# A change to a kernel

A Trainium2 kernel in raw Bass. Each change is traced through the code before it is run; then its result is given, and at the end why.

## The inputs

From the reference program:

~~~python
D_MODEL = 2048
BATCH = 1
SEQ = 256
DEPTH = 1
CONV_WIDTH = D_MODEL // 2
CONV_KERNEL = 31
SSM_WIDTH = D_MODEL // 2
SSM_GROUP = 16
SSM_GROUPS = SSM_WIDTH // SSM_GROUP
SSM_STATE = 64
N_BRANCHES = 2
IN_WIDTH = 2 * CONV_WIDTH + SSM_WIDTH + N_BRANCHES * D_MODEL
PEER_HEADS = 8
PEER_KEYS = 128
PEER_EXPERTS = PEER_KEYS * PEER_KEYS
PEER_QDIM = 256
PEER_HALF = PEER_QDIM // 2
PEER_TOPK = 16
PEER_TOKEN_BLOCK = 128
RMS_EPS = 1e-6
LN_EPS = 1e-5
DT_MIN = 1e-3
DT_MAX = 1e-1
DEPTH_2 = 2
CHUNK = 64
N_MIXERS = 2
EPS = 1e-6
A_HEADS = 16
A_HEAD_DIM = 128
A_INNER = A_HEADS * A_HEAD_DIM
CONV_K = 4
B_HEADS = 16
B_HEAD_DIM = 128
B_INNER = B_HEADS * B_HEAD_DIM
LEFT_CHUNKS = 8
BAND = (LEFT_CHUNKS + 1) * CHUNK
REL_CLIP = 256
_drawn_inputs = setup_inputs
def setup_inputs(seed=0):
    out = dict(first_inputs(seed))
    for name, value in second_inputs(seed + 1).items():
        if name != "x":
            out[name + "_2"] = value
    return out
def setup_inputs(seed=0):
    import zlib
    import numpy as np
    out = dict(_drawn_inputs(seed))
    spreads = {}
    factors = {'b_gate': 6.134,
     'conv_ln_b': 4.147,
     'ssm_a_re': 8.0,
     'ssm_b_re': 2.775,
     'ssm_b_im': 2.827,
     'ssm_c_re': 2.778,
     'ssm_c_im': 2.892,
     'norm_w_2': 3.129,
     'a_out_norm_w_2': 5.368,
     'b_q_norm_w_2': 8.0,
     'b_k_norm_w_2': 8.0}
    for name, (base, spread) in spreads.items():
        noise = np.random.default_rng([zlib.crc32(name.encode()), seed]).standard_normal(out[name].shape)
        drawn = base * np.exp(spread * noise) if base else spread * noise
        out[name] = __import__('jax').numpy.asarray(drawn.astype(out[name].dtype))
    for name, factor in factors.items():
        out[name] = (out[name] * factor).astype(out[name].dtype)
    return out
~~~

## The kernel

This version passes the check below. Parts that the changes do not touch are left out, as marked.

~~~python
from contextlib import ExitStack
import concourse.bass as bass
import concourse.mybir as mybir
import numpy as np
from concourse.alu_op_type import AluOpType as ALU
F32 = mybir.dt.float32
F32R = mybir.dt.float32r
U32 = mybir.dt.uint32
ACT = mybir.ActivationFunctionType
AX_X = mybir.AxisListType.X
P = 128
KB = 256
# ... lines 13 to 18 left out
def param_columns():
    at, cols = 0, {}
# ... lines 21 to 24 left out
        cols[name] = (at, n)
# ... lines 26 to 35 left out
    def add(name, start, n, k=2048):
# ... lines 37 to 75 left out
PLAN, FIRST = weight_plan()
NBLOCK = len(PLAN)
# ... lines 78 to 80 left out
def running(counts):
    out, total = [], 0
    for n in counts:
        total += n
        out.append(total)
# ... lines 86 to 97 stand in the diff
    global EMPTIED
    PAIR[stage] = len(EMPTIED)
# ... lines 100 to 110 left out
FREED = [EMPTIED[:i + 1].count(e) for i, e in enumerate(EMPTIED)]
LN_AFTER = 3
# ... lines 113 to 119 stand in the diff
            elif j == 4 and c - LN_AFTER in (1, 2):
                steps.append(("ln", 0, 2 * (c - LN_AFTER) - 1))
    steps += [("ssm", 8, j) for j in (4, 6, 8)]
    taps = [("conv", c, j) for c in range(PE_CHANNELS, 8, 2) for j in range(6)]
    due = {}
    for i, (n, s) in enumerate((n, s) for n in range(FIRST["glu"], FIRST["val"]) for s in (7, 15)):
        ready = taps and n >= FIRST["glu"] + 4 * (taps[0][1] // 2 + 1)
# ... lines 127 to 152 left out
def plan_cores(events, n_steps):
# ... lines 154 to 158 left out
        core = flight[state["turn"] % len(flight)]
# ... lines 160 to 181 left out
    half_steps, split = halves(), set()
    def call():
        mine = [x for x in next(half_steps, []) if x]
        split.update(x[1] for x in mine if x[0] == "half")
# ... lines 186 to 207 left out
def plan_delta():
    due, forced = {}, {}
    flight, ready, gated, done, split = [], [], [], set(), []
# ... lines 211 to 223 left out
        core = flight[turn % len(flight)]
# ... lines 225 to 277 left out
        self.engine, self.sem, self.n = engine, semaphore, 0
    def wrote(self, instruction):
        instruction.then_inc(self.sem, 1)
        self.n += 1
    def settle(self, but=0):
        self.engine.wait_ge(self.sem, self.n - but)
def build(nc, x, consts, params, weights, bcT, keysT, u_tab, v_tab, a_small, rel_rev, out):
    D, T, NCH = 2048, 256, 16
    TAPS, TAPS_A = 31, 4
# ... lines 287 to 293 left out
    NSLOT, NSLOT_A, NHI, BLOCK = 5, 4, 3, 2048
# ... lines 295 to 297 left out
    def sem(name):
        return ctx.enter_context(nc.semaphore(name))
    ps = ctx.enter_context(nc.psum_tensor("ps", [P, 8, 512], F32))
# ... lines 301 to 310 left out
    def at(kb, *shape, dtype=F32):
        n = int(np.prod(shape))
        if dtype == F32:
            base, size = (0, LOW) if kb < LOW else (LOW, 206 - LOW)
        else:
            base, size = kb, n / KB
        first = int((kb - base) * KB)
        assert first + n <= size * KB, (kb, shape)
        v = place(base, size, dtype)[:, first:first + n]
        if len(shape) == 1:
            return v
        names = "abcd"[:len(shape)]
        sizes = {k: s for k, s in zip(names[1:], shape[1:])}
        return v.rearrange(f"p ({' '.join(names)}) -> p {' '.join(names)}", **sizes)
    def rat(kb, *shape):
        return at(kb, *shape, dtype=F32R)
# ... lines 327 to 332 left out
    def Pm(name, k=0, n=1):
        a = PCOL[name][0] + k
        return par[:, a:a + n]
    ident, ones, upto = C("ident"), C("ones"), C("upto")
    def slot(n):
        return n % NSLOT_A if n < N_A else (n - N_A) % NSLOT
    def loads(n):
        if n < N_A:
            return n // NSLOT_A + 1
        return (n - N_A) // NSLOT + 1 + (N_A // NSLOT_A if slot(n) < NSLOT_A else 0)
    def w_raw(n):
        return at(8 * slot(n), BLOCK)
    def w_lo(n):
        return rat(8 * slot(n), BLOCK)
    def w_hi(n):
# ... lines 348 to 354 stand in the diff
    squares_at = [at(128, NCH, T), at(177, NCH, T), at(145, NCH, T)]
    uT = at(96, 8, T)
    glu = at(104, 8, T + TAPS - 1)
    conv_hi, conv_lo, conv = rat(185, 8, T), rat(113, 8, T), at(113, 8, T)
# ... lines 359 to 362 left out
    co = at(181, 10, NJ)
# ... lines 364 to 374 stand in the diff
    side, sg = at(169, 2, 2, T), at(173, 2, 2, T)
# ... lines 376 to 394 left out
    route = [at(191 + t / 2, NSEL) for t in range(2)]
# ... lines 396 to 401 stand in the diff
    raw = [at(146, 2, T + 3), at(148.25, 2, T + 3)]
# ... lines 403 to 417 left out
    w_loaded = [sem(f"w_loaded{i}") for i in range(NSLOT)]
# ... lines 419 to 424 left out
    act_wrote, dve_wrote, pool_wrote = sem("act_wrote"), sem("dve_wrote"), sem("pool_wrote")
    w_hi_done, w_lo_dve, w_lo_pool = sem("w_hi_done"), sem("w_lo_dve"), sem("w_lo_pool")
    gemm_done, acc_free_act, acc_free_dve = sem("gemm_done"), sem("acc_free_act"), sem("acc_free_dve")
    xT_transposed = sem("xT_transposed")
    squared, ssq_done, root_done = sem("squared"), sem("ssq_done"), sem("root_done")
    h_scaled, h_hi_done = sem("h_scaled"), sem("h_hi_done")
    h_lo_dve, h_lo_pool = sem("h_lo_dve"), sem("h_lo_pool")
    coef_act, coef_dve = sem("coef_act"), sem("coef_dve")
    conv_tapped, conv_hi_done, conv_lo_done = sem("conv_tapped"), sem("conv_hi_done"), sem("conv_lo_done")
# ... lines 434 to 440 stand in the diff
    expert_done, gate_neg, gate_exp, route_done = sem("expert_done"), sem("gate_neg"), sem("gate_exp"), sem("route_done")
# ... lines 442 to 445 left out
    tile_r2, tile_scaled, tile_hi = sem("tile_r2"), sem("tile_scaled"), sem("tile_hi")
    tile_lo_dve, tile_lo_pool = sem("tile_lo_dve"), sem("tile_lo_pool")
# ... lines 448 to 466 left out
    te, ve, se, ge, sy = nc.tensor, nc.vector, nc.scalar, nc.gpsimd, nc.sync
# ... lines 468 to 548 left out
    def tensor_program():
        def mm(out_, lhsT, rhs, start=True, stop=True):
            return te.matmul(out_, lhsT, rhs, start=start, stop=stop, skip_group_check=True)
        def passes(out_, w, x_, start, stop):
            mm(out_, w[0], x_[0], start, False)
            mm(out_, w[0], x_[1], False, False)
            return mm(out_, w[1], x_[0], False, stop)
# ... lines 556 to 563 left out
        def block(n):
            if LO_DVE[n]:
                te.wait_ge(w_lo_dve, LO_DVE[n])
            if LO_POOL[n]:
                te.wait_ge(w_lo_pool, LO_POOL[n])
            width = PLAN[n][3]
            return tuple(v.rearrange("p (k n) -> p k n", n=width) for v in (w_hi(n), w_lo(n)))
# ... lines 571 to 581 stand in the diff
                        acc = acc_bank(pair)
# ... lines 583 to 590 stand in the diff
                            last.then_inc(gemm_done, 1)
                        if tick is not None:
                            tick(m, c * kn + k)
                    f += 1
                    if f % 2 == 0:
                        if after_pair is not None:
                            after_pair(f // 2 - 1)
                        pair += 1
            return pair
        def sum_squares(r, i):
            te.wait_ge(squared, 8 * r + i + 1)
            for half in range(2):
                c = 2 * i + half
                last = mm(ps[:, 3, 0:T], ones, squares_at[r][:, c, :], c == 0, c == NCH - 1)
            if i == 7:
                last.then_inc(ssq_done, 1)
# ... lines 607 to 618 stand in the diff
                te.wait_ge(x_loaded[i // 4], 16)
            acc_free(i)
            acc = acc_bank(i)
            for half in range(2):
                c = 2 * i + half
                for t in range(2):
                    last = te.transpose(acc[:, half, t * P:(t + 1) * P], x_tok[:, t, c * P:(c + 1) * P], ident)
            last.then_inc(xT_transposed, 1)
            if i:
# ... lines 628 to 638 stand in the diff
                te.wait_ge(y_added, LN_AFTER + 1)
# ... lines 640 to 649 left out
        def inputs(c):
# ... lines 651 to 655 left out
                te.wait_ge(acc_free_act, FREED[PAIR["u"] + 3])
                for plane in range(2):
                    for i in range(4):
                        rows = slice(32 * i, 32 * i + 32)
                        last = mm(bank4[:, plane, i, :], bT[rows, plane, :], uT[rows, c, :])
                last.then_inc(bu_done, 1)
        def outputs(c):
                if c in (LN_AFTER, LN_AFTER + 1):
                    te.wait_ge(ln_act, 1 if c == LN_AFTER else 3)
                if c:
                    te.wait_ge(y_added, c)
# ... lines 667 to 678 stand in the diff
                convolution_mean(j)
            elif kind == "ssm":
                ssm(c, j)
        def branch_tick(n, s):
# ... lines 683 to 687 left out
        def convolution(i):
            acc_free(PAIR["taps", i])
            te.wait_ge(acc_free_dve, FREED[PAIR["glu", i]])
            acc = acc_bank(PAIR["taps", i])
            for half in range(2):
                c = 2 * i + half
                for k in range(TAPS):
# ... lines 695 to 697 left out
                    last = mm(acc[:, half, :], dw_diag[:, b % 2, k % 8, :], glu[:, c, k:k + T], k == 0, k == TAPS - 1)
# ... lines 699 to 708 stand in the diff
        def z_ready(k):
# ... lines 710 to 722 left out
        linear(FIRST["w_out"], PAIR["w_out"], 16, 16, (merged_hi, merged_lo), merged_ready, add_x,
               after_pair=squares_behind(1))
# ... lines 725 to 747 left out
        def finish_tile(t, j):
            if j < 4:
                pair = PAIR["tile"] + 4 * t + j
                te.wait_ge(peer_copied, 4 * t + j + 1)
                acc_free(pair)
                for i in range(4):
                    c = 4 * j + i
                    last = te.transpose(ps[:, pair % 3, i * P:(i + 1) * P], peer_tok[:, t, c * P:(c + 1) * P], ident)
                last.then_inc(tile_turned, 1)
            elif j == 4:
                sums = ps[:, 3, 0:2 * P].rearrange("p (a n) -> p a n", a=2)
                te.wait_ge(scores_copied, 16)
                if t:
                    te.wait_ge(tile_r2, t)
                for c in range(NCH):
                    te.wait_ge(tile_sq, 4 * t + c // 4 + 1)
                    last = mm(sums, ones, tile_squares[t][:, :, c, :], c == 0, c == NCH - 1)
                last.then_inc(tile_ssq, 1)
        def peer_step(kind, t, h, j):
# ... lines 767 to 770 left out
            else:
                finish_tile(t, j)
# ... lines 773 to 779 stand in the diff
                peer_step(*step)
# ... lines 781 to 795 left out
        for j in range(13):
# ... lines 797 to 806 stand in the diff
            for k in range(NCH):
                last = passes(ps[0:32, 4, 0:T], (small_hi[:, k, :], small_lo[:, k, :]),
# ... lines 809 to 824 left out
        def delta_step(p, j):
# ... lines 826 to 901 left out
            elif j == 28:
                te.wait_ge(c_vc[p % 2], 4 * (p // 2) + 3)
                te.wait_ge(o_sq, p + 1)
                mm(ps[:, b1, :], ones, d.sqb[:, 0:2, :]).then_inc(o_sum, 1)
# ... lines 906 to 909 left out
        def delta_tick(n, s):
            if (n, s) == (FIRST["a_in"] + 2, 7):
                decay_turn()
            forced_steps(DELTA_DUE.get((n, s), ()), delta_step)
# ... lines 914 to 920 stand in the diff
            elif (p, part) == (0, 1):
# ... lines 922 to 960 left out
        def attention_step(p, j):
# ... lines 962 to 983 left out
            elif j == 7:
# ... lines 985 to 987 left out
                te.wait_ge(acc_free_act, b_ready(p, "v"))
# ... lines 989 to 995 left out
        def attention_tick(n, s):
# ... lines 997 to 999 left out
        n = FIRST["b_in"]
# ... lines 1001 to 1007 stand in the diff
                for half in range(2):
                    w = block(n + half)
# ... lines 1010 to 1047 left out
    def scalar_program():
        link = Link(se, act_wrote)
        def split(n, j):
            if j == 0:
                se.wait_ge(w_loaded[slot(n)], 16 * loads(n))
                if n >= NHI:
# ... lines 1054 to 1061 stand in the diff
                for c in range(BLOCK // kn // P):
                    for k in range(kn):
                        split_tick(m, c * kn + k)
                        if tick is not None:
                            tick(m, c * kn + k)
                    f += 1
                    if f % 2 == 0:
                        if evacuate is not None:
                            se.wait_ge(gemm_done, DONE_AT[m])
                            evacuate(f // 2 - 1, acc_bank(pair), pair)
                        pair += 1
            return pair
        def square(r, i):
            cs = slice(2 * i, 2 * i + 2)
            se.activation(squares_at[r][:, cs], xT[:, cs], ACT.Square).then_inc(squared, 1)
        def rms(r):
# ... lines 1078 to 1087 stand in the diff
                se.wait_ge(cw_done, c - 1)
# ... lines 1089 to 1097 left out
            square(0, i)
# ... lines 1099 to 1107 stand in the diff
        linear(FIRST["u"], PAIR["u"], 8, 16, evac_u)
        se.activation(dt_, Pm("log_dt", 0, NJ), ACT.Exp).then_inc(coef_act, 1)
# ... lines 1110 to 1113 left out
        se.activation(c_, th, ACT.Sin, scale=0.5).then_inc(coef_act, 1)
        def layer_norm(j):
            if j == 0:
                se.wait_ge(ln_summed, 1)
                se.activation(mean, ps[:, 3, 0:T], ACT.Copy, scale=1.0 / 1024).then_inc(ln_act, 1)
# ... lines 1119 to 1141 left out
        def branch_tick(n, s):
# ... lines 1143 to 1157 left out
        def taps_done_by_products(i):
# ... lines 1159 to 1167 left out
            last.then_inc(acc_free_act, 1)
        def evac_gates(first):
            def evac(i, acc, pair):
                f = first + 2 * i
                se.activation(gates[:, f, :], acc[:, 0, :], ACT.Sigmoid, bias=Pm("b_gate", f))
# ... lines 1173 to 1179 stand in the diff
            linear(n, PAIR["glu", q], 2, 16, None, branch_tick)
            linear(n + 2, PAIR["glu", q] + 1, 2, 16, evac_glu(q), branch_tick)
# ... lines 1182 to 1189 left out
        for h in range(2):
            cs = slice(4 * h, 4 * h + 4)
            se.activation(z_hi[:, cs], z_f32[:, cs], ACT.Copy).then_inc(z_hi_done, 1)
# ... lines 1193 to 1203 left out
        n, pair = FIRST["val"], PAIR["val"]
# ... lines 1205 to 1232 left out
        def finish_tile(t, j):
            cols = slice(t * P, (t + 1) * P)
            squares = tile_squares[t]
            sums = ps[:, 3, 0:2 * P].rearrange("p (a n) -> p a n", a=2)
            if j < 4:
                se.wait_ge(acc_free_dve, FREED[PAIR["tile"] + 4 * t + j])
                cs = slice(4 * j, 4 * j + 4)
                se.activation(squares[:, 0, cs, :], xT[:, cs, cols], ACT.Square)
                for c in range(4 * j, 4 * j + 4):
                    last = se.activation(squares[:, 1, c, :], xT[:, c, cols], ACT.Square, scale=Pm("norm_final", c))
                last.then_inc(tile_sq, 1)
            elif j == 4:
                se.wait_ge(tile_ssq, t + 1)
                se.activation(squares[:, 0, 0, :], sums[:, 0, :], ACT.Sqrt, scale=1.0 / D,
                              bias=Pm("eps_rms")).then_inc(tile_root, 1)
# ... lines 1248 to 1258 stand in the diff
            elif kind == "tokens":
# ... lines 1260 to 1262 left out
        def route_tick(n, s):
# ... lines 1264 to 1285 left out
        for n in range(NGROUP):
# ... lines 1287 to 1295 left out
            if g == NGROUP // 2 - 1:
                if t == 0:
                    se.wait_ge(scores_done, 16)
                for b in range(4):
# ... lines 1300 to 1303 left out
                    se.activation(peer_tok[:, t, 512 * b:512 * (b + 1)], ps[:, 4 + b, :],
                                  ACT.Copy).then_inc(peer_copied, 1)
# ... lines 1306 to 1316 stand in the diff
                se.wait_ge(ab_added, 1)
# ... lines 1318 to 1322 left out
                se.activation(neg_a, Pm("a_log", 0, NH), ACT.Exp).then_inc(decay_act, 1)
# ... lines 1324 to 1389 left out
        def half_step(done, last_block, p):
            cs = slice(2 * p, 2 * p + 2)
# ... lines 1392 to 1402 left out
        def delta_tick(n, s):
# ... lines 1404 to 1409 left out
        n, pair = FIRST["a_in"], PAIR["a_in"]
# ... lines 1411 to 1460 left out
        def attention_tick(n, s):
# ... lines 1462 to 1488 left out
        for m, (g, kq) in enumerate(OUT_ORDER):
            n = FIRST["b_out"] + m
            attention_steps(ATTN_FORCED["out", n])
            for t in range(2):
# ... lines 1493 to 1496 left out
                if kq == 3:
# ... lines 1498 to 1501 left out
                    se.activation(y[i % 4], ps[:, ((0, 1), (2, 7))[g % 2][t], :], ACT.Copy).then_inc(y_copied, 1)
    def vector_program():
# ... lines 1504 to 1514 stand in the diff
            for m in range(n, n + n_blocks):
                for c in range(BLOCK // kn // P):
                    for k in range(kn):
                        split_tick(m, c * kn + k)
                        if tick is not None:
                            tick(m, c * kn + k)
                    f += 1
                    if f % 2 == 0:
                        if evacuate is not None:
                            ve.wait_ge(gemm_done, DONE_AT[m])
                            evacuate(f // 2 - 1, acc_bank(pair), pair)
                        pair += 1
            return pair
        def stt(out_, a, s, b, op0, op1):
            return ve.scalar_tensor_tensor(out=out_, in0=a, scalar=s, in1=b, op0=op0, op1=op1)
        def rms(r, gains):
            root = squares_at[r][:, 0, :]
            ve.wait_ge(root_done, r + 1)
            link.wrote(ve.reciprocal(root, root))
# ... lines 1534 to 1552 stand in the diff
        a_re, a_im = Pm("a_re", 0, NJ), Pm("a_im", 0, NJ)
# ... lines 1554 to 1560 left out
        for i, part in enumerate(TWO_PI):
            ve.wait_ge(coef_dve, 4 + i)
            stt(th, n_, -part, th, ALU.mult, ALU.add).then_inc(coef_dve, 1)
# ... lines 1564 to 1609 left out
        def layer_norm(j):
# ... lines 1611 to 1615 left out
            elif j >= 2:
# ... lines 1617 to 1625 left out
                for c0 in (0, 4):
                    ve.wait_ge(conv_hi_done, c0 // 4 + 1)
                    ve.tensor_tensor(conv_lo[:, c0:c0 + 4], conv[:, c0:c0 + 4], conv_hi[:, c0:c0 + 4],
                                     ALU.subtract).then_inc(conv_lo_done, 1)
        def ssm(c, j):
            if j == 6 and c:
                ve.wait_ge(y_done, c)
                stt(uT[:, c - 1, :], uT[:, c - 1, :], Pm("ssm_d", c - 1), ps[:, 3, 0:T], ALU.mult,
                    ALU.add).then_inc(y_added, 1)
            if c < 8:
# ... lines 1636 to 1642 stand in the diff
                for plane in range(2):
# ... lines 1644 to 1648 left out
            if j == 6:
                kr, ki = (wide(k[:, 4 * c:4 * c + 4].unsqueeze(2), [P, 4, 32]) for k in (k_re, k_im))
                ve.wait_ge(bc_loaded[c % 2], 16 * (c // 2 + 1))
                if c:
                    ve.wait_ge(y_done, c)
# ... lines 1654 to 1658 left out
                link.wrote(ve.tensor_tensor(cnew[1], cT[:, 0], ki, ALU.mult))
# ... lines 1660 to 1670 stand in the diff
                ve.wait_ge(phase_done, c + 1)
# ... lines 1672 to 1698 left out
            elif j == 5:
# ... lines 1700 to 1703 left out
                link.settle()
# ... lines 1705 to 1714 stand in the diff
            elif kind == "ln":
# ... lines 1716 to 1718 left out
        def branch_tick(n, s):
            if (n, s) in BRANCH_DUE:
                branch(*BRANCH_DUE[n, s])
        def evac_glu(q):
            def evac(i, acc, pair):
                ve.wait_ge(acc_free_act, FREED[pair])
# ... lines 1725 to 1739 left out
        for h in range(2):
            cs = slice(4 * h, 4 * h + 4)
# ... lines 1742 to 1750 left out
        def evac_wgate(q):
            def evac(i, acc, pair):
# ... lines 1753 to 1760 left out
                ve.tensor_tensor(merged_lo[:, f:f + 2], merged[:, f:f + 2], merged_hi[:, f:f + 2],
                                 ALU.subtract).then_inc(merged_lo_done, 1)
            return evac
        n, pair = FIRST["val"], PAIR["val"]
        for q in range(4):
            pair = linear(n, pair, 2, 8, evac_val(q))
            pair = linear(n + 2, pair, 2, 8, evac_wgate(q))
# ... lines 1768 to 1773 stand in the diff
                link.wrote(ve.max(out=o, in_=values))
# ... lines 1775 to 1822 left out
        def finish_tile(t, j):
# ... lines 1824 to 1830 stand in the diff
                ve.wait_ge(tile_turned, 4 * t + j + 1)
                ve.tensor_tensor(d, d, ps[:, pair % 3, :].rearrange("p (i n) -> p i n", i=4),
# ... lines 1833 to 1862 stand in the diff
            elif kind == "tile":
                finish_tile(t, j)
        def route_tick(n, s):
# ... lines 1866 to 1883 left out
        for n in range(NGROUP):
            for step in ROUTE_GROUP[n]:
# ... lines 1886 to 1898 stand in the diff
        def decays(j):
            if j == 0:
# ... lines 1901 to 1904 left out
                stt(gy_, gx_, -1.0, gx_, ALU.mult, ALU.min).then_inc(decay_dve, 1)
# ... lines 1906 to 1909 left out
                stt(gx_, gx_, 0.0, gy_, ALU.max, ALU.add).then_inc(decay_dve, 1)
# ... lines 1911 to 2012 left out
        def half_step(base, p):
            if p % 2 == 0:
                cs = slice(2 * p, 2 * p + 2)
                ve.wait_ge(half_hi, 2 * base + p + 1)
                ve.tensor_tensor(o_lo[:, cs], o32[:, cs], o_hi[:, cs], ALU.subtract).then_inc(half_lo_dve, 1)
# ... lines 2018 to 2024 left out
                    half_step(0, p)
# ... lines 2026 to 2031 stand in the diff
            pair = linear(n, pair, 2, 16, None if part == 3 else evac_qkv(p, part), delta_tick)
# ... lines 2033 to 2088 left out
        def attention_tick(n, s):
# ... lines 2090 to 2103 left out
    def gpsimd_program():
# ... lines 2105 to 2115 stand in the diff
                for s in range(16):
                    split_tick(m, s)
                    if tick is not None:
                        tick(m, s)
# ... lines 2120 to 2131 stand in the diff
            if j == 0:
                if c == 0:
                    ge.wait_ge(coef_dve, 10)
                elif c >= 2:
                    ge.wait_ge(demod_done, c - 1)
# ... lines 2137 to 2159 left out
        def branch_tick(n, s):
# ... lines 2161 to 2176 left out
        def v_gathers(n):
# ... lines 2178 to 2180 left out
            for i in range(GRP):
                k = g * GRP + i
                if n:
                    ge.wait_ge(v_summed, 4 * (n - 1) + i + 1)
# ... lines 2185 to 2192 left out
        cols = slice(P, 2 * P)
# ... lines 2194 to 2204 stand in the diff
        def delta_step(p, j):
            d = delta[p]
            if j == 3:
                ge.wait_ge(c_exp, 2 * p + 2)
                ge.tensor_tensor(d.E, d.E, wide(upto.unsqueeze(1), [P, NE, P]), ALU.mult).then_inc(c_tri, 1)
            elif j == 4:
                ge.wait_ge(c_a, p + 1)
                masked(p, 0)
            elif j == 6:
                ge.wait_ge(c_z[p % 2], 7 * (p // 2) + 1)
# ... lines 2215 to 2219 left out
        def half_step(base, p):
            if p % 2:
                cs = slice(2 * p, 2 * p + 2)
# ... lines 2223 to 2234 left out
        ticks(FIRST["a_in"], FIRST["a_out"] - FIRST["a_in"], lambda m, s: delta_steps(DELTA_DUE.get((m, s), ())))
# ... lines 2236 to 2298 left out
    for plane, (b, c) in enumerate(((L("ssm_b_re"), L("ssm_c_re")), (L("ssm_b_im"), L("ssm_c_im")))):
# ... lines 2300 to 2328 left out
~~~

## The check

Each version is built for the chip and then run in the instruction-level simulator with its race detector on. The run must end, and the outputs must be finite and agree with the reference within bounds. A version can fail by a data race, a semaphore race, a deadlock, NaN or inf, wrong values, a read of memory that it has not written, or a refusal by the build. The simulator fills memory that was never written with NaN and refuses most reads of bytes that still belong to an earlier tile.

## Change 1, to the kernel above

~~~diff
--- before.py
+++ after.py
@@ -86,12 +86,15 @@
     return out
 MARKS = [min(2, width // P) for _, _, _, width in PLAN]
 DONE_AT = running(MARKS)
+def whole(n):
+    return n < FIRST["conv"] or n in (FIRST["w_q"], FIRST["a_in"], FIRST["b_in"])
 def pool_quarters(n):
-    return 2 if FIRST["glu"] + 4 <= n - 2 < FIRST["val"] else 1
+    return 2 if n - 2 < FIRST["val"] else 1
 POOLQ = [pool_quarters(n) for n in range(NBLOCK)]
-LO_POOL = running(POOLQ)
-LO_DVE = running(4 - q for q in POOLQ)
-TAPS_AFTER = {2: 0, 3: 1}
+SPLIT = running(0 if whole(n) else 1 for n in range(NBLOCK))
+LO_POOL = running(0 if whole(n) else POOLQ[n] for n in range(NBLOCK))
+LO_DVE = running(0 if whole(n) else 4 - POOLQ[n] for n in range(NBLOCK))
+TAPS_AFTER = {}
 PE_CHANNELS = 2 * len(TAPS_AFTER)
 EMPTIED, PAIR = "", {}
 def accumulators(stage, engines):
@@ -113,7 +116,7 @@
 def plan_branches():
     steps = []
     for c in range(8):
-        for j in range(9):
+        for j in (0, 1, 2, 3, 4, 5, 6, 8):
             steps.append(("ssm", c, j))
             if j == 8 and c - LN_AFTER in (0, 1):
                 steps.append(("ln", 0, 2 * (c - LN_AFTER)))
@@ -348,7 +351,9 @@
         return rat(40 + 8 * (n % NHI), BLOCK)
     def quarter(j):
         return slice(j * QUARTER, (j + 1) * QUARTER)
-    hT_hi, hT_lo, hT = rat(64, NCH, T), rat(80, NCH, T), at(80, NCH, T)
+    hT_hi, hT_lo = rat(64, NCH, T), rat(80, NCH, T)
+    h32 = [at(80, NCH, T), at(152, NCH, T), at(112, NCH, T)]
+    tile32 = at(112, 2, NCH, P)
     xT = at(96, NCH, T)
     identr = rat(195.5, P)
     x_tok = at(112, 2, D)
@@ -364,11 +369,11 @@
     (dt_, r_, th, n_, s_, c_, k_re, k_im, m2, tmp) = (co[:, i, :] for i in range(10))
     HALF = T // 2
     phase = [at(153, 2, 4, HALF), at(157, 2, 4, HALF)]
-    work, turned = [at(161, 2, 4, T), at(169, 2, 4, T)], at(32, 2, 4, T)
+    work, turned = [at(161, 2, 4, T), at(169, 2, 4, T)], [at(32, 2, 4, T), at(64, 2, 4, T)]
     phase_tmp = at(177, 2, 4, HALF // 2)
     carry = at(184.75, 2, 2, 4)
     bc_sb = [at(193, 2, 2, P), at(182.25, 2, 2, P)]
-    cnew = [at(184.25, 4, 32), at(195, 4, 32)]
+    cnew = [at(184.25, 4, 32), at(195, 4, 32), at(194.25, 4, 32)]
     z_hi, z_lo, z_f32 = rat(104, 8, T), rat(96, 8, T), at(96, 8, T)
     x_tok2 = at(153, 2, D)
     merged_hi, merged_lo, merged = rat(64, NCH, T), rat(121, NCH, T), at(121, NCH, T)
@@ -396,6 +401,7 @@
     dots = [at(192 + t / 2, NSEL) for t in range(2)]
     coef = [at(193 + t / 2, NSEL) for t in range(2)]
     tile_squares = [at(40, 2, NCH, P), at(136, 2, NCH, P)]
+    tile_gain, tile_inverse = at(189.25, NCH), at(194.5, P)
     o_hi, o_lo, o32 = rat(64, NCH, T), rat(112, NCH, T), at(112, NCH, T)
     a_zg = [at(128 + 2 * i, 2, T) for i in range(3)]
     qkv = [at(134, 6, T), at(140, 6, T)]
@@ -434,7 +440,7 @@
     tap_diag, tap_used = sem("tap_diag"), sem("tap_used")
     ln_summed, ln_act, ln_centered, ln_scaled = sem("ln_summed"), sem("ln_act"), sem("ln_centered"), sem("ln_scaled")
     bu_done, cw_done, modulated, phase_done = sem("bu_done"), sem("cw_done"), sem("modulated"), sem("phase_done")
-    demod_done, ssm_out, y_done, y_added = sem("demod_done"), sem("ssm_out"), sem("y_done"), sem("y_added")
+    demod_done, y_done, y_added = sem("demod_done"), sem("y_done"), sem("y_added")
     z_hi_done, z_lo_done = sem("z_hi_done"), sem("z_lo_done")
     merged_sum, merged_hi_done, merged_lo_done = sem("merged_sum"), sem("merged_hi_done"), sem("merged_lo_done")
     scores_done, scores_copied, scores_ranked = sem("scores_done"), sem("scores_copied"), sem("scores_ranked")
@@ -571,11 +577,18 @@
         def acc_free(pair):
             if pair >= 3:
                 te.wait_ge(acc_free_act if EMPTIED[pair - 3] == "A" else acc_free_dve, FREED[pair - 3])
-        def linear(n, pair, n_blocks, kn, x_, ready=None, tail=None, tick=None, after_pair=None):
+        def linear(n, pair, n_blocks, kn, x_, ready=None, tail=None, tick=None, after_pair=None, entire=None,
+                   halves_ready=None):
             per_block = BLOCK // kn // P
             f = 0
             for m in range(n, n + n_blocks):
-                w = block(m)
+                if whole(m):
+                    te.wait_ge(w_loaded[slot(m)], 16 * loads(m))
+                    w = w_raw(m).rearrange("p (k n) -> p k n", n=P)
+                else:
+                    w = block(m)
+                    if f == 1 and halves_ready is not None:
+                        halves_ready()
                 for c in range(per_block):
                     if f % 2 == 0:
                         acc_free(pair)
@@ -583,8 +596,11 @@
                     for k in range(kn):
                         if f == 0 and ready is not None:
                             ready(k)
-                        last = passes(acc[:, f % 2, :], [v[:, k, c * P:(c + 1) * P] for v in w],
-                                      [v[:, k, :] for v in x_], k == 0, k == kn - 1 and tail is None)
+                        if whole(m):
+                            last = mm(acc[:, f % 2, :], w[:, k, :], entire(k), k == 0, k == kn - 1)
+                        else:
+                            last = passes(acc[:, f % 2, :], [v[:, k, c * P:(c + 1) * P] for v in w],
+                                          [v[:, k, :] for v in x_], k == 0, k == kn - 1 and tail is None)
                         if k == kn - 1:
                             if tail is not None:
                                 last = tail(f, acc[:, f % 2, :])
@@ -607,12 +623,15 @@
         def h_ready(r):
             def wait(k):
                 if k % 4 == 0:
-                    g = k // 4
-                    if g % 2 == 0:
-                        te.wait_ge(h_lo_dve, 2 * r + g // 2 + 1)
-                    else:
-                        te.wait_ge(h_lo_pool, 2 * r + g // 2 + 1)
+                    te.wait_ge(h_scaled, 4 * r + k // 4 + 1)
             return wait
+        def h_halves_ready(r):
+            def wait():
+                te.wait_ge(h_lo_dve, 2 * r)
+                te.wait_ge(h_lo_pool, 2 * r)
+            return wait
+        def h_entire(r):
+            return lambda k: h32[r][:, k, :]
         te.wait_ge(const_loaded, 16)
         for i in range(8):
             if i % 4 == 0:
@@ -628,11 +647,12 @@
                 sum_squares(0, i - 1)
         sum_squares(0, 7)
         h_halves = (hT_hi, hT_lo)
-        linear(FIRST["u"], PAIR["u"], 8, 16, h_halves, h_ready(0))
+        linear(FIRST["u"], PAIR["u"], 8, 16, None, h_ready(0), entire=h_entire(0))
         def convolution_mean(j):
             if j == 0:
                 te.wait_ge(conv_tapped, 8 - PE_CHANNELS)
-                te.wait_ge(acc_free_act, FREED[PAIR["taps", len(TAPS_AFTER) - 1]])
+                if TAPS_AFTER:
+                    te.wait_ge(acc_free_act, FREED[PAIR["taps", len(TAPS_AFTER) - 1]])
                 te.wait_ge(y_added, LN_AFTER)
             else:
                 te.wait_ge(ln_act, 2)
@@ -667,12 +687,13 @@
                 else:
                     te.wait_ge(root_done, 1)
                 te.wait_ge(cw_done, c + 1)
-                te.wait_ge(ssm_out, c + 1)
-                for plane in range(2):
+                te.wait_ge(demod_done, c + 1)
+                A, B = work[c % 2], turned[c % 2]
+                parts = ((cnew[0], A[:, 0]), (cnew[1], A[:, 1]), (cnew[1], B[:, 0]), (cnew[2], B[:, 1]))
+                for m, (w, v) in enumerate(parts):
                     for i in range(4):
                         rows = slice(32 * i, 32 * i + 32)
-                        last = mm(ps[rows, 3, 0:T], cnew[plane][:, i, :], work[c % 2][:, plane, i, :],
-                                  plane == 0, plane == 1)
+                        last = mm(ps[rows, 3, 0:T], w[:, i, :], v[:, i, :], m == 0, m == 3)
                 last.then_inc(y_done, 1)
         def branch(kind, c, j):
             if kind == "ln" and j in (0, 2):
@@ -699,10 +720,10 @@
                     if k % 8 == 7 or k == TAPS - 1:
                         last.then_inc(tap_used, 1)
         for q in range(4):
-            linear(FIRST["glu"] + 4 * q, PAIR["glu", q], 4, 16, h_halves, tick=branch_tick)
+            linear(FIRST["glu"] + 4 * q, PAIR["glu", q], 4, 16, None, tick=branch_tick, entire=h_entire(0))
             if q in TAPS_AFTER:
                 convolution(TAPS_AFTER[q])
-        linear(FIRST["gate1"], PAIR["gate1"], 32, 16, h_halves, tick=branch_tick)
+        linear(FIRST["gate1"], PAIR["gate1"], 32, 16, None, tick=branch_tick, entire=h_entire(0))
         linear(FIRST["conv"], PAIR["conv"], 8, 8, (conv_hi, conv_lo), conv_ready, tick=branch_tick)
         for step in BRANCH_REST:
             branch(*step)
@@ -773,7 +794,8 @@
         def route_tick(n, s):
             if (n, s) in ROUTE_DUE:
                 peer_step(*ROUTE_DUE[n, s])
-        linear(FIRST["w_q"], PAIR["w_q"], 16, 16, h_halves, h_ready(1), tick=route_tick)
+        linear(FIRST["w_q"], PAIR["w_q"], 16, 16, h_halves, h_ready(1), tick=route_tick, entire=h_entire(1),
+               halves_ready=h_halves_ready(1))
         for n in range(NGROUP):
             t, g = group_of(n)
             for step in ROUTE_GROUP[n]:
@@ -797,10 +819,10 @@
             finish_tile(1, j)
         def tile_ready(k):
             if k % 4 == 0:
-                g = k // 4
-                te.wait_ge(tile_lo_dve, 4 + g // 2 + 1)
-                if g % 2:
-                    te.wait_ge(tile_lo_pool, g // 2 + 1)
+                te.wait_ge(tile_scaled, 4 + k // 4 + 1)
+        def tile_halves_ready():
+            te.wait_ge(tile_lo_dve, 6)
+            te.wait_ge(tile_lo_pool, 2)
         def decay_product():
             te.wait_ge(small_lo_done, 1)
             te.wait_ge(peer_copied, 8)
@@ -914,7 +936,9 @@
         n = FIRST["a_in"]
         pair = PAIR["a_in"]
         for p, part in A_ORDER:
-            pair = linear(n, pair, 2, 16, h_halves, tile_ready if n == FIRST["a_in"] else None, tick=delta_tick)
+            at_first = n == FIRST["a_in"]
+            pair = linear(n, pair, 2, 16, h_halves, tile_ready if at_first else None, tick=delta_tick,
+                          entire=lambda k: tile32[:, :, k, :], halves_ready=tile_halves_ready if at_first else None)
             n += 2
             if (p, part) == (0, 0):
                 decay_product()
@@ -1001,7 +1025,9 @@
         for p, part in b_linears:
             pair = B_PAIR[p, part]
             if part != "v":
-                linear(n, pair, 2, 16, h_halves, h_ready(2) if n == FIRST["b_in"] else None, tick=attention_tick)
+                at_first = n == FIRST["b_in"]
+                linear(n, pair, 2, 16, h_halves, h_ready(2) if at_first else None, tick=attention_tick,
+                       entire=h_entire(2), halves_ready=h_halves_ready(2) if at_first else None)
             else:
                 acc_free(pair)
                 acc_free(pair + 1)
@@ -1054,8 +1080,9 @@
                     se.wait_ge(gemm_done, DONE_AT[n - NHI])
             se.activation(w_hi(n)[:, quarter(j)], w_raw(n)[:, quarter(j)], ACT.Copy).then_inc(w_hi_done, 1)
         def split_tick(n, s):
-            if s % 4 == 0 and n + 2 < (FIRST["a_in"] if n < FIRST["a_in"] else NBLOCK):
-                split(n + 2, s // 4)
+            m = n + 2
+            if s % 4 == 0 and m < (FIRST["a_in"] if n < FIRST["a_in"] else NBLOCK) and not whole(m):
+                split(m, s // 4)
         def linear(n, pair, n_blocks, kn, evacuate=None, tick=None):
             f = 0
             for m in range(n, n + n_blocks):
@@ -1078,10 +1105,10 @@
             se.wait_ge(ssq_done, r + 1)
             se.activation(squares_at[r][:, 0, :], ps[:, 3, 0:T], ACT.Sqrt, scale=1.0 / D,
                           bias=Pm("eps_rms")).then_inc(root_done, 1)
-            for g in range(4):
+            for g in range(4 if r else 0):
                 cs = slice(4 * g, 4 * g + 4)
                 se.wait_ge(h_scaled, 4 * r + g + 1)
-                se.activation(hT_hi[:, cs], hT[:, cs], ACT.Copy).then_inc(h_hi_done, 1)
+                se.activation(hT_hi[:, cs], h32[r][:, cs], ACT.Copy).then_inc(h_hi_done, 1)
         def load_bc(c):
             if c >= 2:
                 se.wait_ge(bu_done, c - 1)
@@ -1099,9 +1126,6 @@
         se.wait_ge(const_loaded, 16)
         se.activation(identr, ident, ACT.Copy)
         se.wait_ge(params_loaded, 16)
-        for n in range(2):
-            for j in range(4):
-                split(n, j)
         rms(0)
         def evac_u(i, acc, pair):
             se.activation(uT[:, 2 * i:2 * i + 2, :], acc, ACT.Copy).then_inc(acc_free_act, 1)
@@ -1173,7 +1197,7 @@
                 se.activation(gates[:, f + 1, :], acc[:, 1, :], ACT.Sigmoid,
                               bias=Pm("b_gate", f + 1)).then_inc(acc_free_act, 1)
             return evac
-        for b in range(2):
+        for b in range(2 if TAPS_AFTER else 0):
             diagonals_of_taps(b)
         for q in range(4):
             n = FIRST["glu"] + 4 * q
@@ -1248,11 +1272,11 @@
                 se.wait_ge(tile_r2, t + 1)
                 root2 = squares[:, 1, 0, :]
                 se.activation(root2, root2, ACT.Sqrt, scale=1.0 / D, bias=Pm("eps_rms")).then_inc(tile_root, 1)
-            elif j >= 9:
-                g = j - 9
+            elif j < 9:
+                g = j - 5
                 cs = slice(4 * g, 4 * g + 4)
                 se.wait_ge(tile_scaled, 4 * t + g + 1)
-                se.activation(hT_hi[:, cs, cols], hT[:, cs, cols], ACT.Copy).then_inc(tile_hi, 1)
+                se.activation(hT_hi[:, cs, cols], tile32[:, t, cs, :], ACT.Copy).then_inc(tile_hi, 1)
         def peer_step(kind, t, h, j):
             if kind == "route":
                 routing(t, h, j)
@@ -1306,11 +1330,10 @@
         se.dma_start(small_w, a_small).then_inc(small_loaded, 16)
         for j in range(13):
             finish_tile(1, j)
+        for j in range(4):
+            split(FIRST["a_in"] + 1, j)
         se.wait_ge(small_loaded, 16)
         se.activation(small_hi, small_w, ACT.Copy).then_inc(small_hi_done, 1)
-        for n in range(FIRST["a_in"], FIRST["a_in"] + 2):
-            for j in range(4):
-                split(n, j)
         ab = ps[:, 4, 0:64].rearrange("p (t s h) -> p h t s", t=2, s=2)
         def decays(j):
             if j == 0:
@@ -1504,11 +1527,11 @@
         link = Link(ve, dve_wrote)
         def split(m, j):
             q = quarter(j)
-            ve.wait_ge(w_hi_done, 4 * m + j + 1)
+            ve.wait_ge(w_hi_done, 4 * (SPLIT[m] - 1) + j + 1)
             ve.tensor_tensor(w_lo(m)[:, q], w_raw(m)[:, q], w_hi(m)[:, q], ALU.subtract).then_inc(w_lo_dve, 1)
         def split_tick(n, s):
             m, j = n + 2, s // 4
-            if s % 4 == 0 and m < (FIRST["a_in"] if n < FIRST["a_in"] else NBLOCK) and j >= POOLQ[m]:
+            if s % 4 == 0 and m < (FIRST["a_in"] if n < FIRST["a_in"] else NBLOCK) and j >= POOLQ[m] and not whole(m):
                 split(m, j)
         def linear(n, pair, n_blocks, kn, evacuate=None, tick=None):
             f = 0
@@ -1534,19 +1557,16 @@
             link.settle()
             for g in range(4):
                 for c in range(4 * g, 4 * g + 4):
-                    last = stt(hT[:, c, :], xT[:, c, :], Pm(gains, c), root, ALU.mult, ALU.mult)
+                    last = stt(h32[r][:, c, :], xT[:, c, :], Pm(gains, c), root, ALU.mult, ALU.mult)
                 last.then_inc(h_scaled, 1)
-                if g % 2 == 0:
-                    cs = slice(4 * g, 4 * g + 4)
-                    ve.wait_ge(h_hi_done, 4 * r + g + 1)
-                    ve.tensor_tensor(hT_lo[:, cs], hT[:, cs], hT_hi[:, cs], ALU.subtract).then_inc(h_lo_dve, 1)
+            for g in (0, 2) if r else ():
+                cs = slice(4 * g, 4 * g + 4)
+                ve.wait_ge(h_hi_done, 4 * (r - 1) + g + 1)
+                ve.tensor_tensor(hT_lo[:, cs], h32[r][:, cs], hT_hi[:, cs], ALU.subtract).then_inc(h_lo_dve, 1)
         for i in range(8):
             ve.wait_ge(xT_transposed, i + 1)
             ve.tensor_copy(xT[:, 2 * i:2 * i + 2, :], acc_bank(i)).then_inc(acc_free_dve, 1)
         ve.wait_ge(params_loaded, 16)
-        for n in range(2):
-            for j in range(POOLQ[n], 4):
-                split(n, j)
         ve.wait_ge(acc_free_dve, 8)
         rms(0, "norm_mix")
         linear(FIRST["u"], PAIR["u"], 8, 16)
@@ -1636,7 +1656,7 @@
                 space(c, j)
         def space(c, j):
             cT = bc_sb[c % 2][:, 1].rearrange("p q (i n) -> p q i n", i=4)
-            E, A, B = phase[c % 2], work[c % 2], turned
+            E, A, B = phase[c % 2], work[c % 2], turned[c % 2]
             cosb, sinb = (wide(E[:, i].unsqueeze(1), [P, 2, 4, HALF]) for i in range(2))
             h0, h1 = slice(0, HALF), slice(HALF, T)
             def scans(h):
@@ -1660,11 +1680,10 @@
                 link.settle()
                 link.wrote(ve.tensor_tensor(cT[:, 0], cT[:, 1], kr, ALU.mult))
                 link.settle()
+                ve.tensor_scalar(cnew[2], cnew[0], -1.0, None, ALU.mult)
                 stt(cnew[1], cnew[1], -1.0, cT[:, 0], ALU.mult, ALU.subtract).then_inc(cw_done, 1)
             elif j == 1:
                 bank4 = ps[:, 4:8, :].rearrange("p i (q t) -> p q i t", q=2)
-                if c:
-                    ve.wait_ge(ssm_out, c)
                 if c >= 2:
                     ve.wait_ge(y_done, c - 1)
                 ve.wait_ge(bu_done, c + 1)
@@ -1705,10 +1724,6 @@
                 for h in (h0, h1):
                     last = ve.tensor_tensor(B[:, :, :, h], B[:, :, :, h], sinb, ALU.mult)
                 last.then_inc(demod_done, 1)
-            elif j == 7:
-                ve.wait_ge(demod_done, c + 1)
-                ve.tensor_tensor(A[:, 0], A[:, 0], B[:, 1], ALU.subtract)
-                ve.tensor_tensor(A[:, 1], A[:, 1], B[:, 0], ALU.add).then_inc(ssm_out, 1)
         def branch(kind, c, j):
             if kind == "conv":
                 convolution(c, j)
@@ -1768,6 +1783,7 @@
             n += 4
         linear(FIRST["w_out"], PAIR["w_out"], 16, 16)
         rms(1, "norm_ffn")
+        link.wrote(ve.tensor_tensor(tile_gain, Pm("norm_final", 0, NCH), Pm("norm2a", 0, NCH), ALU.mult))
         def top16(values, vals_out, idx_out):
             for r in range(2):
                 o, ix = vals_out[:, 8 * r:8 * r + 8], idx_out[:, 8 * r:8 * r + 8]
@@ -1824,7 +1840,7 @@
             cols = slice(t * P, (t + 1) * P)
             x_ = xT[:, :, cols]
             sums = ps[:, 3, 0:2 * P].rearrange("p (a n) -> p a n", a=2)
-            root, root2 = tile_squares[t][:, 0, 0, :], tile_squares[t][:, 1, 0, :]
+            root, root2 = tile_inverse, tile_squares[t][:, 1, 0, :]
             if j < 4:
                 pair = PAIR["tile"] + 4 * t + j
                 d = x_[:, 4 * j:4 * j + 4]
@@ -1833,30 +1849,35 @@
                                  ALU.add).then_inc(acc_free_dve, 1)
             elif j == 4:
                 ve.wait_ge(tile_root, 2 * t + 1)
-                link.wrote(ve.reciprocal(root, root))
+                link.settle()
+                link.wrote(ve.reciprocal(root, tile_squares[t][:, 0, 0, :]))
                 link.settle()
                 link.wrote(ve.tensor_tensor(root2, sums[:, 1, :], root, ALU.mult))
                 link.settle()
                 ve.tensor_tensor(root2, root2, root, ALU.mult).then_inc(tile_r2, 1)
             elif j < 9:
-                for c in range(4 * (j - 5), 4 * (j - 5) + 4):
-                    last = stt(x_[:, c, :], x_[:, c, :], Pm("norm_final", c), root, ALU.mult, ALU.mult)
-                link.wrote(last)
-            else:
-                g = j - 9
-                cs = slice(4 * g, 4 * g + 4)
+                g = j - 5
                 if g == 0:
                     ve.wait_ge(tile_root, 2 * t + 2)
                     ve.wait_ge(gemm_done, DONE_AT[FIRST["a_in"] - 1])
                     link.wrote(ve.reciprocal(root2, root2))
                     link.settle()
+                    link.wrote(ve.tensor_tensor(root2, root2, root, ALU.mult))
+                    link.settle()
                 for c in range(4 * g, 4 * g + 4):
-                    last = stt(hT[:, c, cols], x_[:, c, :], Pm("norm2a", c), root2, ALU.mult, ALU.mult)
+                    last = stt(tile32[:, t, c, :], x_[:, c, :], tile_gain[:, c:c + 1], root2, ALU.mult, ALU.mult)
                 last.then_inc(tile_scaled, 1)
-                if t == 0 or g % 2 == 0:
-                    ve.wait_ge(tile_hi, 4 * t + g + 1)
-                    ve.tensor_tensor(hT_lo[:, cs, cols], hT[:, cs, cols], hT_hi[:, cs, cols],
-                                     ALU.subtract).then_inc(tile_lo_dve, 1)
+                if t == 0:
+                    tile_low(t, g)
+            else:
+                for c in range(4 * (j - 9), 4 * (j - 9) + 4):
+                    last = stt(x_[:, c, :], x_[:, c, :], Pm("norm_final", c), root, ALU.mult, ALU.mult)
+                link.wrote(last)
+        def tile_low(t, g):
+            cols, cs = slice(t * P, (t + 1) * P), slice(4 * g, 4 * g + 4)
+            ve.wait_ge(tile_hi, 4 * t + g + 1)
+            ve.tensor_tensor(hT_lo[:, cs, cols], tile32[:, t, cs, :], hT_hi[:, cs, cols],
+                             ALU.subtract).then_inc(tile_lo_dve, 1)
         def peer_step(kind, t, h, j):
             if kind == "route":
                 routing(t, h, j)
@@ -1886,13 +1907,14 @@
                 peer_step(*step)
             if n + 1 < NGROUP:
                 u_dots(n + 1)
-        for j in range(13):
+        for j in range(9):
             finish_tile(1, j)
+        for g in (0, 2):
+            tile_low(1, g)
+        for j in range(POOLQ[FIRST["a_in"] + 1], 4):
+            split(FIRST["a_in"] + 1, j)
         ve.wait_ge(small_hi_done, 1)
         ve.tensor_tensor(small_lo, small_w, small_hi, ALU.subtract).then_inc(small_lo_done, 1)
-        for n in range(FIRST["a_in"], FIRST["a_in"] + 2):
-            for j in range(POOLQ[n], 4):
-                split(n, j)
         for r in raw:
             link.wrote(ve.memset(r[:, :, 0:TAPS_A - 1], 0.0))
         ab = ps[:, 4, 0:64].rearrange("p (t s h) -> p h t s", t=2, s=2)
@@ -2026,6 +2048,8 @@
         def delta_tick(n, s):
             if (n, s) == (FIRST["a_in"] + 2, 11):
                 decays(0)
+            elif s == 14 and 0 <= n - FIRST["a_in"] - 4 < 4:
+                finish_tile(1, 9 + n - FIRST["a_in"] - 4)
             delta_steps(DELTA_DUE.get((n, s), ()))
         n, pair = FIRST["a_in"], PAIR["a_in"]
         for p, part in A_ORDER:
@@ -2105,11 +2129,11 @@
         link = Link(ge, pool_wrote)
         def split_tick(n, s):
             m, j = n + 2, s // 4
-            if s % 4 == 0 and m < (FIRST["a_in"] if n < FIRST["a_in"] else NBLOCK) and j < POOLQ[m]:
+            if s % 4 == 0 and m < (FIRST["a_in"] if n < FIRST["a_in"] else NBLOCK) and j < POOLQ[m] and not whole(m):
                 split(m, j)
         def split(m, j):
             q = quarter(j)
-            ge.wait_ge(w_hi_done, 4 * m + j + 1)
+            ge.wait_ge(w_hi_done, 4 * (SPLIT[m] - 1) + j + 1)
             ge.tensor_tensor(w_lo(m)[:, q], w_raw(m)[:, q], w_hi(m)[:, q], ALU.subtract).then_inc(w_lo_pool, 1)
         def ticks(n, n_blocks, tick=None):
             for m in range(n, n + n_blocks):
@@ -2120,12 +2144,8 @@
         def rms(r):
             for g in (1, 3):
                 cs = slice(4 * g, 4 * g + 4)
-                ge.wait_ge(h_hi_done, 4 * r + g + 1)
-                ge.tensor_tensor(hT_lo[:, cs], hT[:, cs], hT_hi[:, cs], ALU.subtract).then_inc(h_lo_pool, 1)
-        for n in range(2):
-            for j in range(POOLQ[n]):
-                split(n, j)
-        rms(0)
+                ge.wait_ge(h_hi_done, 4 * (r - 1) + g + 1)
+                ge.tensor_tensor(hT_lo[:, cs], h32[r][:, cs], hT_hi[:, cs], ALU.subtract).then_inc(h_lo_pool, 1)
         ticks(FIRST["u"], 8)
         def fill_phase(c, j):
             E = phase[c % 2]
@@ -2194,11 +2214,10 @@
         for g in (1, 3):
             cs = slice(4 * g, 4 * g + 4)
             ge.wait_ge(tile_hi, 4 + g + 1)
-            ge.tensor_tensor(hT_lo[:, cs, cols], hT[:, cs, cols], hT_hi[:, cs, cols],
+            ge.tensor_tensor(hT_lo[:, cs, cols], tile32[:, 1, cs, :], hT_hi[:, cs, cols],
                              ALU.subtract).then_inc(tile_lo_pool, 1)
-        for n in range(FIRST["a_in"], FIRST["a_in"] + 2):
-            for j in range(POOLQ[n]):
-                split(n, j)
+        for j in range(POOLQ[FIRST["a_in"] + 1]):
+            split(FIRST["a_in"] + 1, j)
         def masked(p, l):
             d = delta[p]
             ge.tensor_tensor(d.Am, d.A, level(l), ALU.mult).then_inc(c_am[p % 2], 1)
~~~

### Trace

1. The hunks in diff order.
   - Plan: `whole(n)` marks blocks used unsplit (n < conv, plus the first w_q, a_in and b_in blocks). `SPLIT`, `LO_POOL`, `LO_DVE` are recounted, `TAPS_AFTER` is emptied, and ssm step 7 is dropped.
   - Buffers: `h32` at 80/152/112, `tile32` at 112, `turned` doubled at 32/64, a third `cnew` at 194.25, `tile_gain` at 189.25, `tile_inverse` at 194.5. `ssm_out` is removed.
   - Tensor: `linear` gains the single fp32 product and `halves_ready`. `h_ready` waits on `h_scaled`. `outputs` does four products per group instead of two.
   - Scalar and Pool: opening splits and round 0 halves are removed, and Pool's split waits use `SPLIT`.
   - Vector: `rms` writes `h32[r]`, `space` j==6 adds a negate into `cnew[2]`, and j==7 is gone. `finish_tile` is reordered, its last four steps for t=1 moving to `delta_tick`.

2. Split counts. `split` on Scalar increments `w_hi_done` once per quarter, only for blocks that are not whole. The first split block m=conv has `SPLIT[m]` = 1, so Vector and Pool wait for 4·0+j+1. Block conv+1 waits for 4+j+1. Scalar issues them in the same order, guarded by the same `not whole(m)`. At a_in, the tick stops before m=a_in. Block a_in is whole, and a_in+1 is split explicitly on all three engines. The counts close.

3. Do the round counts fit? `h_hi_done` now gets four increments for r=1 and four for r=2. The waits are 4(r-1)+g+1, so 1..4 and 5..8. `h_lo_dve` gets 2 per round from r=1, and `h_halves_ready(r)` waits 2r: 2, then 4. Pool is the same. `h_scaled` still gets 4 per round including r=0, and `h_ready(r)` waits 4r+1..4r+4. All agree.

4. Whole blocks: who orders raw weight reads? `te.wait_ge(w_loaded[slot(m)], 16 * loads(m))` precedes them, the wait Scalar uses before a split. `w_lo` already lay in the raw slot, so slot reuse needed the block's product to be over. The reload waits themselves are left out. `whole` blocks before conv have kn=16, so `n=P` gives 16 × 128 = 2048 columns, one output per block. Operands are both fp32, which TensorE takes.

5. Tile counts. For t=1, `tile_scaled` reaches 8, and `tile_ready` waits 4+k//4+1 = 5..8. `tile_lo_dve` gets four for t=0 and two from `tile_low(1, 0)` and `tile_low(1, 2)`, which makes 6. `tile_lo_pool` gets 2. These match `tile_halves_ready`. `tile_gain` folds norm_final·norm2a and `root2*root` restores the first root, so the value equals the old two-step scaling.

6. `turned[1]` at 64..72 KiB. Is hT_hi live there? Round 0 no longer writes hT_hi, and merged_hi (64..80) belongs to the later val stage, after `BRANCH_REST`. `h32[0]` at 80..96 is clear of it. With j==7 removed, A and B are freed by `y_done` ≥ c-1 for c ≥ 2, the buffers being alternated by c % 2. That closes.

7. The algebra of `outputs`. The old step formed A0-B1 and A1+B0, then multiplied by cnew[0] and cnew[1]. The new sum is c0·A0 + c1·A1 + c1·B0 + c2·B1 with c2 = -c0, which is equal. `demod_done` ≥ c+1 covers B. A is written by earlier Vector instructions whose lines are left out.

8. The new `cnew[2]` = at(194.25, 4, 32). Its size is 128 fp32 = 0.5 KiB, so it occupies 194.25..194.75. What lies there? `bc_sb[0]` = at(193, 2, 2, P) is 512 fp32 = 2 KiB, so 193..195. Its twin agrees: 182.25 + 2 = 184.25, where cnew[0] starts, and cnew[1] starts at 195. The C half `bc_sb[0][:, 1]` is 194..195, with `cT[:, 0]` at 194..194.5 and `cT[:, 1]` at 194.5..195. So cnew[2] covers the upper half of `cT[:, 0]` and the lower half of `cT[:, 1]`.

9. Does timing separate the uses? Take c=0, where `cT` is in `bc_sb[0]`. The tail of j==6 runs:
   - `link.wrote(ve.tensor_tensor(cT[:, 0], cT[:, 1], kr, ALU.mult))`
   - `link.settle()`
   - `ve.tensor_scalar(cnew[2], cnew[0], -1.0, None, ALU.mult)` writes 194.25..194.75
   - `stt(cnew[1], cnew[1], -1.0, cT[:, 0], ALU.mult, ALU.subtract)` reads 194..194.5

   The read of 194.25..194.5 follows the write directly with no semaphore between. The Trainium skill (VectorE, the DRAIN section) states that a same-engine read after write is not made safe by the DRAIN that follows each Vector instruction. Whichever order occurs, the pair is unordered. If the write lands first, i = 2 and 3 of cnew[1] get -cnew[0] in place of C1·k_re. This repeats at c = 0, 2, 4, 6.

10. A second conflict on the same bytes. `load_bc(c)` on the Scalar queue waits `bu_done` ≥ c-1 and `cw_done` ≥ c-1. The c=2 load into `bc_sb[0]` needs only cw_done ≥ 1, reached as soon as channel 0's C work ends. TensorE reads cnew[2] for channel 0 later, after `demod_done` ≥ 1. No printed wait makes that DMA follow `y_done` ≥ 1, so it may overwrite the negated weights while they are needed. For odd c, the negate can also write into `bc_sb[0]` around the load for the next even channel.

11. Remaining places. `tile_inverse` at 194.5..195 clears coef (193..194 for NSEL up to 128) and identr at 195.5. Its life into a_in against left-out delta buffers cannot be settled here. `tile32[:, :, k, :]` is [P, 2, 128] against a 256-column output, equal in element count. Whether the builder wants equal shapes is not shown.

12. Ranking. The overlap of cnew[2] with `bc_sb[0]` is met at the first ssm channel on every schedule, as an unordered write and read on Vector, with a DMA conflict behind it. Wrong values would follow, but the race detector should report first. The forecast is a data race.

Verdict before the run: it fails with a data race (chance of passing: 4 in 100).

### Result

The version failed with a data race.

~~~text
RaceCondition: Single-core race (core 0)
READ(float32_at_0) without proper synchronization with prior op WRITE(float32_at_0) which is DVE instruction #89, but this READ is only synchronized with DVE instructions through #88.
Prior Instruction I-19258 : DVE TensorScalarPtr wait:S[dve_wrote]>=30 out=[dt.float32@float32_at_0_set+33344:[[36352, 128], [1, 128]]] in=[dt.float32@float32_at_0_set+30784:[[36352, 128], [1, 128]], -1] op0=AluOpType.mult reverse0=False op1=AluOpType.bypass reverse1=False apply_transpose=False is_tensor_scalar_addr=False is_scalar_tensor_tensor=False is_tensor_tensor_scan=False negate_second_output=False 
Current Instruction I-19259 : DVE TensorScalarPtr out=[dt.float32@float32_at_0_set+33536:[[36352, 128], [1, 128]]] in=[dt.float32@float32_at_0_set+33536:[[36352, 128], [1, 128]], -1, dt.float32@float32_at_0_set+33280:[[36352, 128], [1, 128]]] op0=AluOpType.mult reverse0=False op1=AluOpType.subtract reverse1=False apply_transpose=False is_tensor_scalar_addr=False is_scalar_tensor_tensor=True is_tensor_tensor_scan=False negate_second_output=False  update:S[cw_done]++1
~~~

## Trying a fix

Steps 8 to 10 found this. With rows of 36352 floats based at 64 KiB, 33344 is `cnew[2]` at 194.25, written by instruction #89; offset 33280 is `cT[:, 0]` at 194, read by I-19259. The write also spoils C data. `cnew[2]` needs its own bytes.

~~~diff
--- before.py
+++ after.py
@@ -374,5 +374,5 @@
     carry = at(184.75, 2, 2, 4)
     bc_sb = [at(193, 2, 2, P), at(182.25, 2, 2, P)]
-    cnew = [at(184.25, 4, 32), at(195, 4, 32), at(194.25, 4, 32)]
+    cnew = [at(184.25, 4, 32), at(195, 4, 32), at(72, 4, 32)]
     z_hi, z_lo, z_f32 = rat(104, 8, T), rat(96, 8, T), at(96, 8, T)
     x_tok2 = at(153, 2, D)
~~~

Bytes 72 to 72.5 lay in `hT_hi`, which was live through the branches before and is not written in round 0 now; `turned[1]` ends at 72. The wait on `y_done` ≥ c before the C work protects reuse, and the `bc_sb[0]` load no longer touches the weights. `merged_hi` comes after the last output. The remaining risk is a hidden fault: `tile_gain`, `tile_inverse` and `tile32` share space with buffers whose lines are left out. Chance of passing: 66 in 100.

The patched version passed the check.

The run confirms that moving `cnew[2]` to 72 closes the reported race; the patched version was not run on a chip. The patch cures the fault, adds no wait and gives up no part of the change. That no left-out buffer is live at 72 to 72.5 in this stage cannot be read from the printed lines; only the passing run supports it. No run tested the load of step 10 alone. That `tile_gain`, `tile_inverse` and `tile32` share space with buffers "whose lines are left out" was a guess, as no printed line shows it. No other printed place needs mending.

## Why change 1 failed

The deciding rule, from the message and the Trainium skill's VectorE page, is that a same-engine read after write on VectorE needs a wait or an explicit drain between the two. Before the change `cnew` had only two buffers, both outside `bc_sb[0]`, and ssm step 7 supplied the sign by a subtraction, so no negate stood before the read. A wait alone would have ordered the pair and still delivered wrong weights. A chip would likely be harmed too (not run).

The trace in hindsight. The forecast was right. Steps 8 and 9 decided it, and both hold. Step 10, the load into `bc_sb[0]` over live weights, rests on printed waits plus left-out lines and was not reported; the patched version does not have it, since `cnew[2]` has left that buffer. Its pass also settles, for the simulator, the doubts of step 11 about the [P, 2, 128] operand and the life of `tile_inverse`, and the left-out writes to A in step 7.

To carry over. When a change adds a small buffer at a hand-picked address, compute its byte range against every buffer live in the same stage, including the operands of the very next instruction on the same engine.
